# Hybrid block stack: delta rule, top-k sparse attention, forget-gate attention, MLPs

A Trainium2 kernel in raw Bass, and a series of changes to it. Each change is traced through the code, then its result is given.

Each engine runs its own program inside one `nc.Block()`, and phases are separated by `barrier`, in which four engines drain, add 1 to `phase_done` and wait for four times the phase count. In a projection segment the sync program loads weight blocks into two slots of `wraw`, ScalarE and GpSimd split them into high and low parts, TensorE multiplies, ScalarE empties PSUM and in many segments VectorE finishes the result; `lo_done`, `block_done`, `acc_free` and `post_done` order these steps. Attention runs twice through `att_loop`, first with the top-k mask and then with the forget-gate decay, as 2 by 4 iterations of `UN` = 10 score tiles. Within an iteration TensorE writes scores (`at_s`), VectorE takes row maxima (`at_mx`), ScalarE exponentiates (`at_p`), and the transposed probabilities meet the values. In the decay call `headrow` selects one row of `decay_row` for each head, and `at_row` tells TensorE that it is ready.

## The inputs

The reference program's inputs, by name, type and shape:

~~~text
x: float32 [1, 512, 1024]
meta_tokens: float32 [16, 1024]
norm1_w: float32 [1, 1024]
w_in: float32 [1, 1024, 9248]
dn_conv_w: float32 [1, 5, 3072]
A_log: float32 [1, 2, 8]
dt_bias: float32 [1, 2, 8]
dn_norm_w: float32 [1, 128]
sc_conv_w: float32 [1, 3, 1024]
w_branch_dn: float32 [1, 1024, 1024]
w_branch_sc: float32 [1, 1024, 1024]
w_out: float32 [1, 1024, 1024]
norm2_w: float32 [1, 1024]
w_gate_up: float32 [1, 1024, 5632]
w_down: float32 [1, 2816, 1024]
final_norm_w: float32 [1024]
meta_tokens_2: float32 [16, 1024]
attn_norm_2: float32 [2, 1024]
mlp_norm_2: float32 [2, 1024]
mlp_w1_2: float32 [2, 1024, 4096]
mlp_w2_2: float32 [2, 4096, 1024]
a_w_in_2: float32 [1, 1024, 2120]
a_q_gain_2: float32 [1, 64]
a_k_gain_2: float32 [1, 64]
a_w_out_2: float32 [1, 1024, 1024]
kv_norm_2: float32 [1024]
kv_w_2: float32 [1024, 2064]
kv_f_bias_2: float32 [16]
kv_k_gain_2: float32 [64]
b_w_q_2: float32 [1, 1024, 1024]
b_q_gain_2: float32 [1, 64]
b_w_out_2: float32 [1, 1024, 1024]
~~~

## The kernel

This version passes the check below. Parts that the changes do not touch are left out, as marked.

~~~python
from collections import namedtuple
import numpy as np
import concourse.bass as bass
from concourse import mybir
F32 = mybir.dt.float32
F32R = mybir.dt.float32r
ALU = mybir.AluOpType
ACT = mybir.ActivationFunctionType
AX = mybir.AxisListType
P = 128
DM = 1024
KT = DM // P
NMETA, SEQ = 16, 512
T = NMETA + SEQ
HT = T // 2
C = 106
NCH = -(-T // C)
TS = NCH * C
ROWS = [min(C, T - t * C) for t in range(NCH)]
ENDS = [min(C * (t + 1), T) for t in range(NCH)]
H1, NG, GH = 8, 2, 4
FF1 = 2816
FF1_PARTS = [8, 8, 6]
FF2_PARTS = [8, 8, 8, 8]
LEVELS = 7
TOPK = 128
NEG = -1.0e30
LOWEST = -3.0e38
EPS = 1.0e-6
Blk = namedtuple("Blk", "c i")
def num(b):
    return b.c + 2 * b.i
def slot(b):
    return b.c % 2
# ... lines 35 to 37 left out
def plan_segments():
# ... lines 39 to 43 left out
    add("ba", 2)
    add("qkv", 24)
    add("z", 8)
    add("sc", 24)
# ... lines 48 to 67 left out
SEGS, NB = plan_segments()
def wait(e, sem, value):
    if isinstance(value, int) and value <= 0:
        return
    e.wait_ge(sem, value)
def blocks(e, seg, body, first=0, last=0):
    pairs = seg.n // 2
    for i in range(first):
        for u in range(2):
            body(2 * i + u, u, Blk(seg.b0 + 2 * i + u, 0))
    if pairs - last > first:
        with e.Fori(first, pairs - last) as i:
            for u in range(2):
                body(i * 2 + u, u, Blk(seg.b0 + u, i))
# ... lines 82 to 92 left out
def build_program(nc, io, stop=None, nb=NB):
    w, out = io["w"], io["out"]
    base = 16512
    F = 4 * T
    at = {"x": base}
    def place(name, shape, dt, offset):
        return nc.alloc_sbuf_tensor_at(name, shape, dt, offset=offset)
    def region(start):
        pos = [start]
        def sb(name, shape, dt=F32):
            n = 4
            for s in shape[1:]:
                n *= s
            n = -(-n // 32) * 32
            off = pos[0]
            pos[0] += n
            return place(name, shape, dt, off)
        sb.pos = pos
        return sb
# ... lines 112 to 120 left out
    stage = keep("stage", [P, 2 * T])
    ident = keep("ident", [P, P])
    ones = keep("ones", [P, P])
    win128 = keep("win128", [P, 31])
# ... lines 125 to 202 left out
    pc = rsc("pc", [P, T + 2])
    bst = rsc("bst", [P, T])
    r2 = region(phase_at)
    pf = r2("pf", [P, 24 * T])
    vtok = r2("vtok", [C, NCH, DM])
    causal = r2("causal", [C, C])
    assert r2.pos[0] <= nc.sbuf_usable_end, r2.pos[0]
    rdsa = region(phase_at + 17 * F)
    wi = rdsa("wi", [8, T])
    bias = rdsa("bias", [C, NCH, T])
    assert rdsa.pos[0] <= phase_at + 24 * F
    rv = region(phase_at + 24 * F + NCH * 256 * 4)
    cossin = rv("cossin", [P, 2, T])
    rot = rv("rot", [P, P])
    wit = rv("wit", [C, NCH, 8])
    assert rv.pos[0] <= phase_at + 24 * F + NCH * DM * 4
    rt = region(a_at)
    qz = rt("qz", [P, 2, T])
    score = [rt(f"score{u}", [C, T]) for u in range(2)]
    prob = [rt(f"prob{u}", [C, T]) for u in range(2)]
    ptr = [rt(f"ptr{u}", [C, T]) for u in range(2)]
    otok = rt("otok", [C, NCH * P])
    headrow = rt("headrow", [16, 2, C])
    rowmax = rt("rowmax", [C, 2 * NCH])
    rowsum = rt("rowsum", [C, 2 * NCH])
    rowinv = rt("rowinv", [C, 2 * NCH])
    top8 = rt("top8", [C, NCH * 8])
    lfneg = rt("lfneg", [16, T])
    decay_row = lfneg
    cneg = rt("cneg", [16, T])
    assert rt.pos[0] <= b_at
    rtk = region(a_at)
    work = rtk("work", [C, NCH, T])
    ps = nc.alloc_psum_tensor("ps", [P, 8, 512], F32)
    SEMS = {}
    def sem(name):
        SEMS[name] = nc.alloc_semaphore(name)
# ... lines 240 to 244 left out
    post_done = sem("post_done")
    phase_done = sem("phase_done")
    const_in, const2_in, out_sent = sem("const_in"), sem("const2_in"), sem("out_sent")
    nsq, nused, nsum, nroot, nscaled, nhi, nlo = map(sem, (
        "norm_square", "norm_square_used", "norm_sum", "norm_root", "norm_scaled", "norm_hi", "norm_lo"))
# ... lines 250 to 277 left out
    def barrier(e, who):
        phases[who] += 1
        e.drain().then_inc(phase_done, 1)
        e.wait_ge(phase_done, 4 * phases[who])
    def bank(b, rows=P, n=HT, off=0):
        return ps[0:rows, b, off:off + n]
# ... lines 284 to 287 left out
    def tile_at(buf, m, n=T, off=0):
        step = TS if buf is qkv or buf is oacc else T
        return buf[:, bass.ds(m * step + off, n)]
    def load_weights(sp):
        def load(b):
            wait(sp, lo_done, num(b) - 1)
            sp.dma_start(wraw[:, slot(b) * DM:(slot(b) + 1) * DM],
                         w[bass.ds(num(b), 1)].rearrange("a p n -> (a p) n")).then_inc(raw_full[slot(b)], 16)
        load(Blk(0, 0))
        load(Blk(1, 0))
        with sp.Fori(1, nb // 2) as i:
            for u in range(2):
                src = w[bass.ds(sp.snap(i * 2 + u), 1)].rearrange("a p n -> (a p) n")
                sp.wait_ge(lo_done, i * 2 + (u - 1))
                sp.dma_start(wraw[:, u * DM:(u + 1) * DM], src).then_inc(raw_full[u], 16)
        if nb % 2:
            load(Blk(nb - 1, 0))
# ... lines 305 to 311 left out
    def split_lo(pool, b):
# ... lines 313 to 316 left out
        pool.tensor_tensor(wl[:, s * DM:(s + 1) * DM], wraw[:, s * DM:(s + 1) * DM],
                           wh[:, s * DM:(s + 1) * DM].bitcast(F32), ALU.subtract).then_inc(lo_done, 1)
    def products(pe, b, xh, xl, k):
        s = slot(b)
# ... lines 321 to 331 left out
    def pe_segment(pe, name, xh, xl):
        seg = SEGS[name]
        if name in ("ya", "yb", "wout") or name[:2] in ("dn", "do"):
            pe.wait_ge(post_done, before[name] + 2)
        blocks(pe, seg, lambda j, u, b: products(pe, b, xh, xl, seg.k), first=1 if seg.b0 == 0 else 0)
    def acc(b, rows=P):
        return pair_of(2 * slot(b), rows)
    def stage_at(u):
        return stage[:, u * T:(u + 1) * T]
    def pool_segment(pool, name):
        seg = SEGS[name]
        last = seg.b0 + seg.n == nb
        blocks(pool, seg, lambda j, u, b: split_lo(pool, nxt(b)), first=1 if seg.b0 == 0 else 0,
               last=1 if last else 0)
    def act_segment(act, name, out, func=ACT.Copy, posts=False, **more):
        seg = SEGS[name]
        last = seg.b0 + seg.n == nb
        if posts:
            act.wait_ge(post_done, before[name] + 2)
        def body(j, u, b):
            split_hi(act, nxt(b))
            act.wait_ge(block_done, num(b) + 1)
            if posts:
                act.wait_ge(post_done, before[name] + j + 1)
            act.activation(two(out(j, u)), acc(b), func, **more).then_inc(acc_free, 1)
        blocks(act, seg, body, last=1 if last else 0)
    def dve_segment(dve, name, post):
        seg = SEGS[name]
        def body(j, u, b):
            dve.wait_ge(acc_free, num(b) + 1)
            post(j, u).then_inc(post_done, 1)
        blocks(dve, seg, body)
# ... lines 364 to 367 left out
    def add_residual(dve):
        def post(j, u):
            return dve.tensor_tensor(tile_at(res, j), tile_at(res, j), stage_at(u), ALU.add)
        return post
    norms = {"pe": 0, "act": 0, "dve": 0, "pool": 0}
    applied = {"act": 0, "dve": 0, "pool": 0}
    def pe_norm(pe):
        k = norms["pe"]
        norms["pe"] += 1
        for m in range(KT):
            pe.wait_ge(nsq, KT * k + m + 1)
            for h in range(2):
                mm = pe.matmul(ps[:, 4 + h, 0:HT], ones[:, :], sq[m % 2][:, h * HT:(h + 1) * HT],
                               start=(m == 0), stop=(m == KT - 1))
            mm.then_inc(nused, 1)
        pe.drain().then_inc(nsum, 1)
# ... lines 384 to 393 left out
    def dve_norm(dve):
        k = norms["dve"]
        norms["dve"] += 1
        dve.wait_ge(nroot, k + 1)
        dve.reciprocal(rstd[:, :], rstd[:, :])
        dve.drain()
    def dve_norm_apply(dve, gi):
        a = applied["dve"]
        applied["dve"] += 1
        def scale(m, u):
            dve.wait_ge(nlo, KT * a + m + 1)
            dve.scalar_tensor_tensor(stage_at(u), tile_at(res, m), gains[:, bass.ds(m + gi * KT, 1)],
                                     rstd[:, :], ALU.mult, ALU.mult).then_inc(nscaled, 1)
        tiles(dve, KT, scale)
# ... lines 408 to 414 left out
    def pool_norm_apply(pool, xh, xl):
        a = applied["pool"]
        applied["pool"] += 1
        def lo(m, u):
            pool.wait_ge(nhi, KT * a + m + 1)
            pool.tensor_tensor(tile_at(xl, m), stage_at(u), tile_at(xh, m).bitcast(F32),
                               ALU.subtract).then_inc(nlo, 1)
        tiles(pool, KT, lo)
    heads = {"pe": [0, 0], "act": [0, 0], "dve": [0, 0]}
# ... lines 424 to 427 left out
    def pe_headnorm(pe, n, width):
        k, call = count_heads("pe", n)
        rows = 16
        if k:
            pe.wait_ge(happ, k + 2)
        for m in range(n):
            lhs = win128[:, 15 - m:31 - m] if width == P else win64[:, 14 - 2 * m:30 - 2 * m]
            pe.wait_ge(hsq, k + m + 1)
            for h in range(2):
                mm = pe.matmul(ps[0:rows, 4 + h, 0:HT], lhs, sq[m % 2][:, h * HT:(h + 1) * HT],
                               start=(m == 0), stop=(m == n - 1))
            mm.then_inc(hused, 1)
        pe.drain().then_inc(hsum, 1)
        pe.wait_ge(hiv, call + 1)
        for m in range(n):
            if width == P:
                lhs = ident[0:rows, m:m + 1].broadcast_to([rows, P])
            else:
                lhs = spread[:, m * P:(m + 1) * P]
            pe.wait_ge(happ, k + m + 1)
            for h in range(2):
                mm = pe.matmul(ps[:, 4 + 2 * (m % 2) + h, 0:HT], lhs, hinv[0:rows, h * HT:(h + 1) * HT],
                               start=True, stop=True)
            mm.then_inc(hbc, 1)
    def act_headnorm(act, buf, t0, n, width, scale):
# ... lines 453 to 459 left out
        act.activation(two(hroot[0:rows, :]), pair_of(4, rows), ACT.Sqrt, bias=eps[0:rows, 0:1],
                       scale=scale).then_inc(hrt, 1)
    def dve_headnorm(dve, buf, t0, n, width, gain, rowscale=None):
        k, call = count_heads("dve", n)
        rows = 16
# ... lines 465 to 479 left out
    def act_softplus(act, y):
# ... lines 481 to 483 left out
        act.drain()
        act.activation(sp[1][:, :], sp[0][:, :], ACT.Exp, scale=-1.0).then_inc(sp_exp, 1)
    def dve_softplus(dve, out_, y):
        softs["dve"] += 1
# ... lines 488 to 508 left out
    def act_qkv(act):
        def body(j, u, b):
            split_hi(act, nxt(b))
            act.wait_ge(block_done, num(b) + 1)
            act.wait_ge(conv_done, j + 1)
            act.activation(two(cpad[u][:, 2:2 + T]), acc(b), ACT.Copy).then_inc(acc_free, 1)
            if not isinstance(j, int) or j > 0:
                silu(j - 1, 1 - u)
        def silu(j, u):
            act.wait_ge(conv_done, j + 3)
            act.activation(tile_at(qkv, j), cout[u][:, :], ACT.Silu).then_inc(silu_done, 1)
        blocks(act, SEGS["qkv"], body, first=1)
        silu(23, 1)
# ... lines 522 to 527 left out
        def body(j, u, b):
            dve.wait_ge(acc_free, num(b) + 1)
            dve.wait_ge(silu_done, j + 1)
            o = cout[u][:, :]
            for k in range(5):
                tap = convw[:, bass.ds(j * 5 + k, 1)]
                if k == 0:
                    last = dve.tensor_scalar(o, cpad[u][:, 0:T], tap, None, ALU.mult)
                else:
                    dve.drain()
                    last = dve.scalar_tensor_tensor(o, cpad[u][:, k:k + T], tap, o, ALU.mult, ALU.add)
            last.then_inc(conv_done, 1)
        blocks(dve, SEGS["qkv"], body)
    def act_ba(act):
# ... lines 542 to 546 left out
        act.wait_ge(block_done, 2)
        act.activation(two(gdec[:, 0:T]), acc(b1, 16), ACT.Identity, bias=rowvec[:, 0:1]).then_inc(acc_free, 1)
    def dve_decay(dve):
        dve.memset(gdec[:, T:TS], 0.0)
# ... lines 551 to 555 left out
    CW = NCH * 8
# ... lines 557 to 602 left out
    L = LEVELS
    NPE, NACT, NDVE, NPOOL = 6 + 3 * L, 9 + L, 7 + 2 * L, 4 + L
# ... lines 605 to 614 left out
    def pe_delta(pe):
        for u in range(2):
            pe.sem_inc(dpe[u], 1)
        def body(g, c, n):
# ... lines 619 to 647 left out
            for u in range(2):
                d = delta[u]
                on(u, "pool", 4)
                on(u, "act", 5)
                products4(1, u, lambda sl: d["ob"][:, sl], lambda sl: ident[0:C, 0:C]).then_inc(dpe[u], 1)
            for lv in range(1, L):
                for u in range(2):
# ... lines 655 to 699 left out
    def pool_delta(pool):
# ... lines 701 to 703 left out
        def body(g, c, n):
            t0 = [pool.snap(chunk_of(u, c) * C) for u in range(2)]
            h0 = pool.snap(g * GH)
            for u in range(2):
                d = delta[u]
                pool.wait_ge(dact[u], n * NACT + 1)
                pool.tensor_tensor(heads4(d["grow"], C),
                                   scum[:, u, bass.ds(t0[u], C)].unsqueeze(1).broadcast_to([16, GH, C]),
                                   sel[:, u, bass.ds(g, 1), :].rearrange("p a r -> p (a r)").unsqueeze(2)
                                   .broadcast_to([16, GH, C]), ALU.mult).then_inc(dpool[u], 1)
            for u in range(2):
                pool.tensor_copy(heads4(delta[u]["qs"], C), q3[:, bass.ds(h0, GH), bass.ds(t0[u], C)]
# ... lines 716 to 747 left out
        def body(g, c, n):
            h0 = act.snap(g * GH)
            ccs = [act.snap(chunk_of(u, c)) for u in range(2)]
            t0 = [act.snap(ccs[u] * C) for u in range(2)]
            for u in range(2):
                for name, t in (("ks", 8), ("vs", 16)):
                    act.activation(heads4(delta[u][name], C), q3[:, bass.ds(h0 + t, GH), bass.ds(t0[u], C)],
                                   ACT.Copy).then_inc(dact[u], 1)
            for u in range(2):
                d = delta[u]
                act.wait_ge(dpe[u], n * NPE + 2)
                act.activation(d["qd"][:, :], ps[:, 4 * u + 3, 0:W4], ACT.Exp).then_inc(dact[u], 1)
            for u in range(2):
                d = delta[u]
                act.wait_ge(dpe[u], n * NPE + 3)
                act.activation(d["kt"][:, :], ps[0:C, 4 * u, :], ACT.Copy).then_inc(dact[u], 1)
                act.activation(d["vt"][:, :], ps[0:C, 4 * u + 1, :], ACT.Copy).then_inc(dact[u], 1)
            for u in range(2):
                d = delta[u]
                act.wait_ge(ddve[u], n * NDVE + 2)
                act.activation(d["dec"][:, :], d["dec"][:, :], ACT.Exp).then_inc(dact[u], 1)
            for lv in range(1, L):
                for u in range(2):
                    act.wait_ge(dpe[u], n * NPE + (4 + 3 * lv))
                    act.activation(delta[u]["pp"][:, :], ps[0:C, 4 * u, 0:W4], ACT.Copy).then_inc(dact[u], 1)
            for u in range(2):
                d = delta[u]
                act.wait_ge(dpe[u], n * NPE + (5 + 3 * L))
                for r in range(GH):
                    act.activation(d["vn"][:, r * P:(r + 1) * P], ps[0:C, 4 * u + 1, r * P:(r + 1) * P], ACT.Copy,
                                   scale=tok_b[:, bass.ds(ccs[u], 1), bass.ds(h0 + (8 * u + r), 1)]
                                   .rearrange("p a b -> p (a b)")).then_inc(dact[u], 1)
# ... lines 780 to 935 left out
    def dve_relu2(dve, name):
        def post(j, u):
            x = stage_at(u)
            dve.tensor_tensor(x, x, x, ALU.mult)
            dve.drain()
            return split_store(dve, xbh, xbl, j, x)
        dve_segment(dve, name, post)
# ... lines 943 to 952 left out
        def turn(m, u):
            pe.wait_ge(rope_dve, k + m + 1)
            for h in range(2):
                mm = pe.matmul(bank(4 + 2 * u + h), rot[:, :], tile_at(pf, m + t0, HT, h * HT),
                               start=True, stop=True)
            mm.then_inc(rope_pe, 1)
        tiles_odd(pe, n, turn)
    def dve_rope(dve, t0, n):
        k = ropes["dve"]
        ropes["dve"] += n
        def apply(m, u):
            x = tile_at(pf, m + t0)
            dve.drain()
            dve.wait_ge(rope_pe, k + m + 1)
            dve.tensor_tensor(x, x, cossin[:, 0, :], ALU.mult)
            dve.tensor_tensor(two(sq[u][:, :]), pair_of(4 + 2 * u), two(cossin[:, 1, :]), ALU.mult)
            dve.drain()
            dve.tensor_tensor(x, x, sq[u][:, :], ALU.add).then_inc(rope_dve, 1)
        tiles_odd(dve, n, apply)
    def act_vtok(act, t0, n, dst):
        k = vts["act"]
        vts["act"] += n
        def move(m, u):
            act.wait_ge(vt_pe, k + m + 1)
            act.activation(stage_at(u), tile_at(pf, m + t0), ACT.Copy).then_inc(vt_in, 1)
            act.wait_ge(vt_pe, k + m + 3)
            act.activation(dst[:, 0:4, bass.ds(m * P, P)],
# ... lines 980 to 994 left out
    IX = 2 * (NCH - 1)
# ... lines 996 to 998 left out
    def zero_halves(pool):
        pool.memset(qz[64:P, 0, :], 0.0)
        pool.memset(qz[0:64, 1, :], 0.0)
# ... lines 1002 to 1004 left out
    def pool_index(pool):
        def body(m):
            x = tile_at(pf, pool.snap(m + 12))
            pool.wait_ge(ix_pe, m * IX + 2)
            heads_apart(pool, x).then_inc(ix_q, 1)
        zero_halves(pool)
        index_loop(pool, body)
    def pe_index(pe):
        pe.sem_inc(ix_pe, 2)
        def body(m):
            pe.wait_ge(ix_q, m + 1)
            for k in range(IX):
                hh, t = divmod(k, NCH - 1)
                t += 1
                pe.wait_ge(ix_act, m * IX + (k + 1))
                for x, (o, c) in enumerate(pieces(ENDS[t])):
                    mm = pe.matmul(ps[0:ROWS[t], 2 * (k % 2) + x, 0:c], qz[:, hh, C * t:ENDS[t]],
                                   pf[:, 16 * T + o:16 * T + o + c], start=True, stop=True)
                mm.then_inc(ix_pe, 1)
# ... lines 1024 to 1028 left out
    def act_index(act):
        act.sem_inc(ix_act, 2)
        def body(m):
            for k in range(IX):
                n, rows = ENDS[k % (NCH - 1) + 1], ROWS[k % (NCH - 1) + 1]
                act.wait_ge(ix_pe, m * IX + (k + 3))
                act.wait_ge(ix_dve, m * IX + (k + 1))
                act.activation(as_psum(score[k % 2][0:rows, 0:n], n), psum_cols(2 * (k % 2), rows, n),
                               ACT.Relu).then_inc(ix_act, 1)
        index_loop(act, body)
    def rows_of(buf, t):
        return buf[0:ROWS[t], t, 0:ENDS[t]]
    def dve_index(dve):
        for t in range(1, NCH):
            dve.memset(rows_of(bias, t), 0.0)
        dve.sem_inc(ix_dve, 2)
        def body(m):
            for k in range(IX):
                hh, t = divmod(k, NCH - 1)
                t += 1
                if k % (NCH - 1) == 0:
                    dve.drain()
                    head = dve.snap(m * 2 + hh)
                dve.wait_ge(ix_act, m * IX + (k + 3))
                dve.scalar_tensor_tensor(rows_of(bias, t), score[k % 2][0:ROWS[t], 0:ENDS[t]],
                                         wit[0:ROWS[t], t, bass.ds(head, 1)], rows_of(bias, t),
                                         ALU.mult, ALU.add).then_inc(ix_dve, 1)
        index_loop(dve, body)
    def dve_topk(dve):
        dve.drain()
        for t in range(1, NCH):
            x = bias[0:ROWS[t], t, C * t:ENDS[t]]
            dve.scalar_tensor_tensor(x, causal[0:ROWS[t], 0:ROWS[t]], LOWEST / NEG, x, ALU.mult, ALU.add)
        dve.drain()
        for t in range(1, NCH):
            dve.tensor_copy(rows_of(work, t), rows_of(bias, t))
        dve.drain()
        with dve.Fori(0, TOPK // 8):
            for t in range(1, NCH):
                dve.max(top8[0:ROWS[t], 8 * t:8 * t + 8], rows_of(work, t))
            dve.drain()
            for t in range(1, NCH):
                dve.match_replace(rows_of(work, t), top8[0:ROWS[t], 8 * t:8 * t + 8], rows_of(work, t), LOWEST)
            dve.drain()
        for t in range(1, NCH):
            dve.tensor_tensor(rows_of(bias, t), rows_of(work, t), rows_of(bias, t), ALU.is_equal)
        dve.drain()
        for t in range(1, NCH):
            dve.tensor_scalar(rows_of(bias, t), rows_of(bias, t), NEG, None, ALU.mult)
        dve.tensor_copy(bias[:, 0, 0:C], causal[:, :])
    UN = 2 * NCH
    calls = {"pe": 0, "act": 0, "dve": 0, "pool": 0}
    def att_loop(e, who, body):
        call = calls[who]
        calls[who] += 1
        with e.Fori(0, 2) as a:
            with e.Fori(0, 4) as r:
                m = a * 4 + r
                body(a, m, m + 8 * call)
    def pool_attention(pool, fox):
        zero_halves(pool)
        pool.drain().then_inc(at_zero, 1)
        if not fox:
            calls["pool"] += 1
            return
        def body(a, m, g):
            for hh in range(2):
                head = pool.snap(m * 2 + hh)
                if hh == 0:
                    pool.wait_ge(at_s, g * UN + 2)
                pool.tensor_copy(headrow[:, hh, :], ident[0:16, bass.ds(head, 1)].broadcast_to([16, C])
                                 ).then_inc(at_row, 1)
        att_loop(pool, "pool", body)
    def pe_attention(pe, fox):
        v = vtok if fox else vt2
        if not fox:
            for ring in (at_s, at_pt, at_o):
                pe.sem_inc(ring, 2)
        def body(a, m, g):
            def scores(k):
                hh, t = divmod(k, NCH)
                rows = ROWS[t]
                if k >= 2:
                    pe.wait_ge(at_p, g * UN + (k - 1))
                kt_ = m if fox else a + 8
                for x, (o, c) in enumerate(pieces(ENDS[t])):
                    s = ps[0:rows, 2 * (k % 2) + x, 0:c]
                    pe.matmul(s, qz[:, hh, t * C:ENDS[t]], pf[:, bass.ds(kt_ * T + o, c)], start=True, stop=False)
                    if fox:
                        diagonal = o + c == ENDS[t]
                        mm = pe.matmul(s, headrow[:, hh, 0:rows], decay_row[:, o:o + c], start=False,
                                       stop=not diagonal)
                        if diagonal:
                            mm = pe.matmul(ps[0:rows, 2 * (k % 2) + x, c - rows:c], ident[0:rows, 0:rows],
                                           causal[0:rows, 0:rows], start=False, stop=True)
                    else:
                        mm = pe.matmul(s, ident[0:rows, 0:rows], bias[0:rows, t, o:o + c], start=False, stop=True)
                mm.then_inc(at_s, 1)
            def turn(k):
                t = k % NCH
                pe.wait_ge(at_p, g * UN + (k + 1))
                pe.wait_ge(at_pte, g * UN + (k + 1))
                rows = ROWS[t]
                for kb in range(t + 1):
                    mm = pe.transpose(ps[0:ROWS[kb], 4 + kb // 4, (kb % 4) * rows:(kb % 4 + 1) * rows],
                                      prob[k % 2][0:rows, kb * C:ENDS[kb]], ident[0:rows, 0:rows])
                mm.then_inc(at_pt, 1)
            def values(k):
                hh, t = divmod(k, NCH)
                pe.wait_ge(at_pte, g * UN + (k + 2))
                if k >= 2:
                    pe.wait_ge(at_oe, g * UN + (k - 1))
                rows = ROWS[t]
                for kb in range(t + 1):
                    mm = pe.matmul(ps[0:rows, 6 + k % 2, t * 64:(t + 1) * 64],
                                   ptr[k % 2][0:ROWS[kb], kb * rows:(kb + 1) * rows],
                                   v[0:ROWS[kb], kb, bass.ds((m if fox else a) * P + 64 * hh, 64)],
                                   start=(kb == 0), stop=(kb == t))
                mm.then_inc(at_o, 1)
            if fox:
                pe.wait_ge(at_row, m * 2 + 2)
            pe.wait_ge(at_q, g + 1)
            scores(0)
            scores(1)
            pe.wait_ge(at_of, g + 1)
            for k in range(UN):
                if k + 2 < UN:
                    scores(k + 2)
                turn(k)
                if k:
                    values(k - 1)
            values(UN - 1)
            pe.wait_ge(at_oe, g * UN + UN)
            for t in range(NCH):
                for x in range(2):
                    lo, hi = max(t * C, x * HT), min(ENDS[t], (x + 1) * HT)
                    if lo < hi:
                        rows = slice(lo - t * C, hi - t * C)
                        mm = pe.matmul(ps[:, 4 + x, lo - x * HT:hi - x * HT], otok[0:ROWS[t], t * P:(t + 1) * P],
                                       ident[0:ROWS[t], rows], start=True, stop=True)
            mm.then_inc(at_ot, 1)
        att_loop(pe, "pe", body)
    def act_attention(act, fox):
        if not fox:
            act.sem_inc(at_pte, 1)
        act.wait_ge(at_zero, 2 if fox else 1)
        def body(a, m, g):
            def exp(k):
                n, rows = ENDS[k % NCH], ROWS[k % NCH]
                act.wait_ge(at_mx, g * UN + (k + 1))
                act.wait_ge(at_pt, g * UN + (k + 1))
                act.activation(as_psum(prob[k % 2][0:rows, 0:n], n), psum_cols(2 * (k % 2), rows, n), ACT.Exp,
                               bias=rowmax[0:rows, k:k + 1], accum_out=rowsum[0:rows, k:k + 1]).then_inc(at_p, 1)
            def out(k):
                t = k % NCH
                n, rows = min(t + 1, 4) * ROWS[t], ROWS[t]
                act.wait_ge(at_pt, g * UN + (k + 3))
                act.wait_ge(at_o, g * UN + (k + 1))
                last = act.activation(ptr[k % 2][:, 0:n], ps[0:C, 4, 0:n], ACT.Copy)
                if t == 4:
                    last = act.activation(ptr[k % 2][0:rows, n:n + rows], ps[0:rows, 5, 0:rows], ACT.Copy)
                last.then_inc(at_pte, 1)
            x = tile_at(pf, act.snap(m + (16 if fox else 0)))
            act.wait_ge(at_s, g * UN + 2)
            act.activation(qz[0:64, 0, :], x[0:64], ACT.Copy)
            act.activation(qz[64:P, 1, :], x[64:P], ACT.Copy).then_inc(at_q, 1)
            exp(0)
            for k in range(UN):
                if k + 1 < UN:
                    exp(k + 1)
                out(k)
        att_loop(act, "act", body)
    def dve_attention(dve, fox):
        if not fox:
            dve.sem_inc(at_of, 1)
        def body(a, m, g):
            def top(k):
                n, rows = ENDS[k % NCH], ROWS[k % NCH]
                dve.wait_ge(at_s, g * UN + (k + 3))
                dve.tensor_reduce(rowmax[0:rows, k:k + 1], psum_cols(2 * (k % 2), rows, n),
                                  AX.X if n <= 512 else AX.XY, ALU.max, negate=True).then_inc(at_mx, 1)
            def out(k):
                hh, t = divmod(k, NCH)
                rows = ROWS[t]
                dve.wait_ge(at_o, g * UN + (k + 3))
                dve.reciprocal(rowinv[0:rows, k:k + 1], rowsum[0:rows, k:k + 1])
                dve.drain()
                dve.tensor_scalar(otok[0:rows, t * P + 64 * hh:t * P + 64 * hh + 64],
                                  ps[0:rows, 6 + k % 2, t * 64:(t + 1) * 64], rowinv[0:rows, k:k + 1], None,
                                  ALU.mult).then_inc(at_oe, 1)
            for k in range(UN):
                top(k)
                if k >= 2:
                    out(k - 2)
            out(UN - 2)
            out(UN - 1)
            dve.wait_ge(at_ot, g + 1)
            dve.tensor_scalar(two(tile_at(xbh, m)), pair_of(4), 1.0, None, ALU.mult)
            dve.drain()
            dve.tensor_tensor(two(tile_at(xbl, m)), pair_of(4), two(tile_at(xbh, m).bitcast(F32)),
                              ALU.subtract)
            dve.drain().then_inc(at_of, 1)
        att_loop(dve, "dve", body)
    def pe_wit(pe):
        for c in range(NCH):
            mm = pe.transpose(ps[0:ROWS[c], 0, c * 8:(c + 1) * 8], wi[:, c * C:ENDS[c]], ident[0:8, 0:8])
        mm.then_inc(wit_pe, 1)
    def act_wit(act):
# ... lines 1237 to 1239 left out
    def act_dsa(act):
        def body(j, u, b):
            split_hi(act, nxt(b))
            act.wait_ge(block_done, num(b) + 1)
            if isinstance(j, int) and j == 17:
                act.activation(two(wi[:, :]), acc(b, 8), ACT.Copy, scale=8 ** -0.5 * 64 ** -0.5).then_inc(acc_free, 1)
            else:
                act.activation(two(tile_at(pf, j)), acc(b), ACT.Copy).then_inc(acc_free, 1)
        blocks(act, SEGS["dsa"], body, last=1)
    def act_foxf(act):
        b = Blk(SEGS["foxf"].b0, 0)
        split_hi(act, nxt(b))
        act.wait_ge(block_done, num(b) + 1)
        act.activation(two(lfneg[:, :]), acc(b, 16), ACT.Copy).then_inc(acc_free, 1)
    def dve_forget(dve):
        dve.tensor_scalar(lfneg[:, :], lfneg[:, :], rowvec[:, 2:3], -1.0, ALU.add, ALU.mult)
        dve.drain()
        dve_softplus(dve, cneg[:, :], lfneg[:, :])
        dve.memset(sp[0][:, :], 1.0)
        dve.drain()
        dve.tensor_tensor_scan(lfneg[:, :], sp[0][:, :], cneg[:, :], 0.0, ALU.mult, ALU.add)
    def up(j, u):
        return stage_at(u)
    consts = (
        (res[:, :].rearrange("p (k t) -> p k t", t=T), io["x"].rearrange("k p t -> p k t")),
        (gains[:, :], io["gains"]), (headgain[:, 0:5], io["headgain"]), (rowvec[:, 0:4], io["rowvec"]),
        (ident[:, :], io["ident"]), (win128[:, :], io["win128"]), (win64[:, :], io["win64"]),
        (convw[:, :], io["convw"]), (scw[:, :], io["scw"]), (tri[:, :, :], io["tri"]),
        (masks[:, :, :, :], io["masks"]), (sel[:, :, :, :], io["sel"]))
    def loaded(e):
        e.wait_ge(const_in, 16 * len(consts))
    with nc.Block() as block:
        @block.tensor
        def _(pe):
            loaded(pe)
            for ring in (nused, hused, vt_pe):
                pe.sem_inc(ring, 2)
            pe.wait_ge(prep_dve_ones, 1)
            pe_norm(pe)
            barrier(pe, "pe")
            pe_segment(pe, "ba", xah, xal)
            pe_segment(pe, "qkv", xah, xal)
            if stop == "qkv": return
            pe_headnorm(pe, 16, P)
            barrier(pe, "pe")
            pe_prep(pe)
            barrier(pe, "pe")
            if stop == "prep": return
            pe_delta(pe)
            barrier(pe, "pe")
            if stop == "delta": return
            pe_headnorm(pe, 8, P)
            barrier(pe, "pe")
            pe_segment(pe, "z", xah, xal)
            pe_segment(pe, "sc", xah, xal)
            pe_segment(pe, "gates", xah, xal)
            pe_segment(pe, "ya", xbh, xbl)
            pe_segment(pe, "yb", xah, xal)
            pe_segment(pe, "wout", xbh, xbl)
            barrier(pe, "pe")
            if stop == "wout": return
            pe_norm(pe)
            barrier(pe, "pe")
            for p in range(len(FF1_PARTS)):
                pe_segment(pe, f"gu{p}", xah, xal)
                pe_segment(pe, f"dn{p}", xbh, xbl)
            barrier(pe, "pe")
            pe_norm(pe)
            barrier(pe, "pe")
            barrier(pe, "pe")
            if stop == "first": return
            pe_norm(pe)
            barrier(pe, "pe")
            pe_segment(pe, "dsa", xah, xal)
            barrier(pe, "pe")
            if stop == "dsaproj": return
            pe_headnorm(pe, 8, 64)
            pe_headnorm(pe, 2, 64)
            barrier(pe, "pe")
            pe_rope(pe, 0, 10)
            pe_rope(pe, 12, 5)
            barrier(pe, "pe")
            pe_vtok(pe, 2)
            pe_wit(pe)
            barrier(pe, "pe")
            if stop == "vtok": return
            pe_index(pe)
            barrier(pe, "pe")
            if stop == "index": return
            pe_attention(pe, False)
            barrier(pe, "pe")
            if stop == "dsa": return
            pe_segment(pe, "dsa_out", xbh, xbl)
            barrier(pe, "pe")
            pe_norm(pe)
            barrier(pe, "pe")
            for p in range(len(FF2_PARTS)):
                pe_segment(pe, f"up0_{p}", xah, xal)
                pe_segment(pe, f"down0_{p}", xbh, xbl)
            barrier(pe, "pe")
            if stop == "mlp0": return
            pe_norm(pe)
            barrier(pe, "pe")
# ... lines 1343 to 1350 left out
            barrier(pe, "pe")
            if stop == "foxprep": return
            pe_attention(pe, True)
            barrier(pe, "pe")
            if stop == "fox": return
            pe_segment(pe, "fox_out", xbh, xbl)
            barrier(pe, "pe")
# ... lines 1358 to 1469 left out
        def _(dve):
# ... lines 1471 to 1509 left out
            tiles(dve, KT, lambda m, u: dve.scalar_tensor_tensor(
                tile_at(res, m), tile_at(res, m), gains[:, bass.ds(m + 2 * KT, 1)], rstd[:, :],
                ALU.mult, ALU.mult))
            barrier(dve, "dve")
            barrier(dve, "dve")
            if stop == "first": return
            dve_norm(dve)
            dve_norm_apply(dve, 3)
            barrier(dve, "dve")
            barrier(dve, "dve")
            if stop == "dsaproj": return
            dve_headnorm(dve, pf, 0, 8, 64, headgain[:, 1:2])
            dve_headnorm(dve, pf, 8, 2, 64, headgain[:, 2:3])
            barrier(dve, "dve")
            dve_rope(dve, 0, 10)
            dve_rope(dve, 12, 5)
            barrier(dve, "dve")
            barrier(dve, "dve")
            if stop == "vtok": return
            dve_index(dve)
            dve_topk(dve)
            barrier(dve, "dve")
            if stop == "index": return
            dve_attention(dve, False)
            barrier(dve, "dve")
            if stop == "dsa": return
            dve_segment(dve, "dsa_out", add_residual(dve))
            barrier(dve, "dve")
            dve_norm(dve)
            dve_norm_apply(dve, 4)
            barrier(dve, "dve")
            for p in range(len(FF2_PARTS)):
                dve_relu2(dve, f"up0_{p}")
                dve_segment(dve, f"down0_{p}", add_residual(dve))
            barrier(dve, "dve")
            if stop == "mlp0": return
            dve_norm(dve)
            dve_norm_apply(dve, 5)
            dve_norm_apply(dve, 6)
            barrier(dve, "dve")
            barrier(dve, "dve")
            dve_forget(dve)
            dve_headnorm(dve, pf, 0, 8, 64, headgain[:, 3:4])
            dve_headnorm(dve, pf, 16, 8, 64, headgain[:, 4:5])
            barrier(dve, "dve")
            barrier(dve, "dve")
            if stop == "foxprep": return
            dve_attention(dve, True)
            barrier(dve, "dve")
            if stop == "fox": return
            dve_segment(dve, "fox_out", add_residual(dve))
            barrier(dve, "dve")
            dve_norm(dve)
            dve_norm_apply(dve, 7)
            barrier(dve, "dve")
            for p in range(len(FF2_PARTS)):
# ... lines 1566 to 1569 left out
        def _(pool):
            pool.sem_inc(nlo, 2)
            pool_norm_apply(pool, xah, xal)
            split_lo(pool, Blk(0, 0))
            barrier(pool, "pool")
            pool_segment(pool, "ba")
            pool_segment(pool, "qkv")
            if stop == "qkv": return
            barrier(pool, "pool")
            barrier(pool, "pool")
            if stop == "prep": return
            pool_delta(pool)
            barrier(pool, "pool")
            if stop == "delta": return
            barrier(pool, "pool")
            for name in ("z", "sc", "gates", "ya", "yb", "wout"):
                pool_segment(pool, name)
            barrier(pool, "pool")
            if stop == "wout": return
            pool_norm_apply(pool, xah, xal)
            barrier(pool, "pool")
            for p in range(len(FF1_PARTS)):
                pool_segment(pool, f"gu{p}")
                pool_segment(pool, f"dn{p}")
            barrier(pool, "pool")
            barrier(pool, "pool")
            barrier(pool, "pool")
            if stop == "first": return
            pool_norm_apply(pool, xah, xal)
            barrier(pool, "pool")
            pool_segment(pool, "dsa")
            barrier(pool, "pool")
            if stop == "dsaproj": return
            barrier(pool, "pool")
            barrier(pool, "pool")
            barrier(pool, "pool")
            if stop == "vtok": return
            pool_index(pool)
            barrier(pool, "pool")
            if stop == "index": return
            pool_attention(pool, False)
            barrier(pool, "pool")
            if stop == "dsa": return
            pool_segment(pool, "dsa_out")
            barrier(pool, "pool")
            pool_norm_apply(pool, xah, xal)
            barrier(pool, "pool")
            for p in range(len(FF2_PARTS)):
                pool_segment(pool, f"up0_{p}")
                pool_segment(pool, f"down0_{p}")
            barrier(pool, "pool")
            if stop == "mlp0": return
            pool_norm_apply(pool, xah, xal)
            pool_norm_apply(pool, xbh, xbl)
            barrier(pool, "pool")
            pool_segment(pool, "foxkv")
            pool_segment(pool, "foxf")
            pool_segment(pool, "foxq")
            barrier(pool, "pool")
            barrier(pool, "pool")
            barrier(pool, "pool")
            if stop == "foxprep": return
            pool_attention(pool, True)
            barrier(pool, "pool")
            if stop == "fox": return
            pool_segment(pool, "fox_out")
            barrier(pool, "pool")
            pool_norm_apply(pool, xah, xal)
            barrier(pool, "pool")
            for p in range(len(FF2_PARTS)):
                pool_segment(pool, f"up1_{p}")
                pool_segment(pool, f"down1_{p}")
            barrier(pool, "pool")
        @block.sync
        def _(sp):
            for dst, src in consts:
                sp.dma_start(dst, src).then_inc(const_in, 16)
            load_weights(sp)
            if stop is not None: sp.wait_ge(phase_done, 4 * phases["pe"]); [sp.dma_start(io["d_" + n], eval(n)).then_inc(out_sent, 16) for n in () if 0]; k = 0
            for n, v in (dict(vtok=[("pf17", pf[:, 0:17 * T])], index=[("bias%d" % t, rows_of(bias, t)) for t in range(NCH)]).get(stop, []) if stop else []): k += 16; sp.dma_start(io[n], v).then_inc(out_sent, 16)
            if stop is not None: sp.wait_ge(out_sent, k) if k else 0; return
            sp.wait_ge(phase_done, 4 * phases["pe"])
            sp.dma_start(out.rearrange("k p t -> p k t"),
                         res[:, :].rearrange("p (k t) -> p k t", t=T)[:, :, NMETA:T]).then_inc(out_sent, 16)
            sp.wait_ge(out_sent, 16)
def constants():
    f = np.float32
    ident = np.eye(P, dtype=f)
    win128 = np.zeros((P, 31), f)
    win128[:, 15] = 1
    win64 = np.zeros((P, 30), f)
    win64[0:64, 14] = 1
    win64[64:128, 15] = 1
    s, i = np.arange(C)[:, None], np.arange(C)[None, :]
    tri = np.stack([s <= i, s >= i], 1).astype(f)
    masks = np.zeros((C, 2, LEVELS, C), f)
# ... lines 1666 to 1679 left out
    cossin = np.stack([np.tile(np.cos(ang).T, (4, 1)), np.tile(np.sin(ang).T, (4, 1))], 1).astype(f)
# ... lines 1681 to 1750 left out
def kernel(**inputs):
# ... lines 1752 to 1755 left out
    for name, v in lay_inputs(inputs).items():
        arrays[f"in_{name}"] = v
        io[name] = nc.dram_tensor(f"in_{name}", v.shape, mybir.dt.from_np(v.dtype), kind="ExternalInput").ap()
    io["out"] = nc.dram_tensor("out", (KT, P, SEQ), F32, kind="ExternalOutput").ap()
# ... lines 1760 to 1763 left out
~~~

## The check

Each version is built for the chip and then run in the instruction-level simulator with its race detector on. The run must end, and the outputs must be finite and agree with the reference within bounds. A version can fail by a data race (a PSUM bank conflict among them), a semaphore race, a deadlock, NaN or inf, wrong values, a read of memory that it has not written, or a refusal by the build. The simulator fills memory that was never written with NaN and refuses most reads of bytes that still belong to an earlier tile.

## Change 1, to the kernel above

~~~diff
--- before.py
+++ after.py
@@ -4,6 +4,7 @@
 from concourse import mybir
 F32 = mybir.dt.float32
 F32R = mybir.dt.float32r
+BF16 = mybir.dt.bfloat16
 ALU = mybir.AluOpType
 ACT = mybir.ActivationFunctionType
 AX = mybir.AxisListType
@@ -22,6 +23,7 @@
 FF1 = 2816
 FF1_PARTS = [8, 8, 6]
 FF2_PARTS = [8, 8, 8, 8]
+PARTS = 80
 LEVELS = 7
 TOPK = 128
 NEG = -1.0e30
@@ -100,7 +102,7 @@
     def region(start):
         pos = [start]
         def sb(name, shape, dt=F32):
-            n = 4
+            n = 2 if dt == BF16 else 4
             for s in shape[1:]:
                 n *= s
             n = -(-n // 32) * 32
@@ -206,6 +208,8 @@
     pf = r2("pf", [P, 24 * T])
     vtok = r2("vtok", [C, NCH, DM])
     causal = r2("causal", [C, C])
+    mask16 = r2("mask16", [C, NCH, T], BF16)
+    ident16 = r2("ident16", [P, C], BF16)
     assert r2.pos[0] <= nc.sbuf_usable_end, r2.pos[0]
     rdsa = region(phase_at + 17 * F)
     wi = rdsa("wi", [8, T])
@@ -222,13 +226,13 @@
     prob = [rt(f"prob{u}", [C, T]) for u in range(2)]
     ptr = [rt(f"ptr{u}", [C, T]) for u in range(2)]
     otok = rt("otok", [C, NCH * P])
-    headrow = rt("headrow", [16, 2, C])
+    headrow = rt("headrow", [PARTS, 2, C], BF16)
+    decay_row = rt("decay_row", [PARTS, T], BF16)
     rowmax = rt("rowmax", [C, 2 * NCH])
     rowsum = rt("rowsum", [C, 2 * NCH])
     rowinv = rt("rowinv", [C, 2 * NCH])
     top8 = rt("top8", [C, NCH * 8])
     lfneg = rt("lfneg", [16, T])
-    decay_row = lfneg
     cneg = rt("cneg", [16, T])
     assert rt.pos[0] <= b_at
     rtk = region(a_at)
@@ -1074,8 +1078,9 @@
             dve.tensor_tensor(rows_of(bias, t), rows_of(work, t), rows_of(bias, t), ALU.is_equal)
         dve.drain()
         for t in range(1, NCH):
-            dve.tensor_scalar(rows_of(bias, t), rows_of(bias, t), NEG, None, ALU.mult)
-        dve.tensor_copy(bias[:, 0, 0:C], causal[:, :])
+            dve.tensor_scalar(rows_of(mask16, t), rows_of(bias, t), NEG, None, ALU.mult)
+        dve.tensor_copy(mask16[:, 0, 0:C], causal[:, :])
+        dve.tensor_copy(ident16[:, :], ident[:, 0:C])
     UN = 2 * NCH
     calls = {"pe": 0, "act": 0, "dve": 0, "pool": 0}
     def att_loop(e, who, body):
@@ -1085,20 +1090,9 @@
             with e.Fori(0, 4) as r:
                 m = a * 4 + r
                 body(a, m, m + 8 * call)
-    def pool_attention(pool, fox):
+    def pool_attention(pool):
         zero_halves(pool)
         pool.drain().then_inc(at_zero, 1)
-        if not fox:
-            calls["pool"] += 1
-            return
-        def body(a, m, g):
-            for hh in range(2):
-                head = pool.snap(m * 2 + hh)
-                if hh == 0:
-                    pool.wait_ge(at_s, g * UN + 2)
-                pool.tensor_copy(headrow[:, hh, :], ident[0:16, bass.ds(head, 1)].broadcast_to([16, C])
-                                 ).then_inc(at_row, 1)
-        att_loop(pool, "pool", body)
     def pe_attention(pe, fox):
         v = vtok if fox else vt2
         if not fox:
@@ -1119,10 +1113,11 @@
                         mm = pe.matmul(s, headrow[:, hh, 0:rows], decay_row[:, o:o + c], start=False,
                                        stop=not diagonal)
                         if diagonal:
-                            mm = pe.matmul(ps[0:rows, 2 * (k % 2) + x, c - rows:c], ident[0:rows, 0:rows],
-                                           causal[0:rows, 0:rows], start=False, stop=True)
+                            mm = pe.matmul(ps[0:rows, 2 * (k % 2) + x, c - rows:c], ident16[0:rows, 0:rows],
+                                           mask16[0:rows, 0, 0:rows], start=False, stop=True)
                     else:
-                        mm = pe.matmul(s, ident[0:rows, 0:rows], bias[0:rows, t, o:o + c], start=False, stop=True)
+                        mm = pe.matmul(s, ident16[0:rows, 0:rows], mask16[0:rows, t, o:o + c], start=False,
+                                       stop=True)
                 mm.then_inc(at_s, 1)
             def turn(k):
                 t = k % NCH
@@ -1146,7 +1141,7 @@
                                    start=(kb == 0), stop=(kb == t))
                 mm.then_inc(at_o, 1)
             if fox:
-                pe.wait_ge(at_row, m * 2 + 2)
+                pe.wait_ge(at_row, m + 1)
             pe.wait_ge(at_q, g + 1)
             scores(0)
             scores(1)
@@ -1201,6 +1196,9 @@
     def dve_attention(dve, fox):
         if not fox:
             dve.sem_inc(at_of, 1)
+        else:
+            dve.memset(headrow[:, :, :], 0.0)
+            dve.drain()
         def body(a, m, g):
             def top(k):
                 n, rows = ENDS[k % NCH], ROWS[k % NCH]
@@ -1216,6 +1214,14 @@
                 dve.tensor_scalar(otok[0:rows, t * P + 64 * hh:t * P + 64 * hh + 64],
                                   ps[0:rows, 6 + k % 2, t * 64:(t + 1) * 64], rowinv[0:rows, k:k + 1], None,
                                   ALU.mult).then_inc(at_oe, 1)
+            if fox:
+                heads_ = [dve.snap(m * 2 + hh) for hh in range(2)]
+                dve.wait_ge(at_s, g * UN + 2)
+                for hh in range(2):
+                    for part in range(3):
+                        last = dve.tensor_copy(headrow[32 * part:32 * part + 16, hh, :],
+                                               ident[0:16, bass.ds(heads_[hh], 1)].broadcast_to([16, C]))
+                last.then_inc(at_row, 1)
             for k in range(UN):
                 top(k)
                 if k >= 2:
@@ -1258,6 +1264,14 @@
         dve.memset(sp[0][:, :], 1.0)
         dve.drain()
         dve.tensor_tensor_scan(lfneg[:, :], sp[0][:, :], cneg[:, :], 0.0, ALU.mult, ALU.add)
+        dve.memset(decay_row[:, :], 0.0)
+        for part in range(3):
+            dve.drain()
+            rows = slice(32 * part, 32 * part + 16)
+            dve.tensor_copy(decay_row[rows, :], lfneg[:, :])
+            dve.drain()
+            if part < 2:
+                dve.tensor_tensor(lfneg[:, :], lfneg[:, :], decay_row[rows, :], ALU.subtract)
     def up(j, u):
         return stage_at(u)
     consts = (
@@ -1607,7 +1621,7 @@
             pool_index(pool)
             barrier(pool, "pool")
             if stop == "index": return
-            pool_attention(pool, False)
+            pool_attention(pool)
             barrier(pool, "pool")
             if stop == "dsa": return
             pool_segment(pool, "dsa_out")
@@ -1629,7 +1643,7 @@
             barrier(pool, "pool")
             barrier(pool, "pool")
             if stop == "foxprep": return
-            pool_attention(pool, True)
+            pool_attention(pool)
             barrier(pool, "pool")
             if stop == "fox": return
             pool_segment(pool, "fox_out")
~~~

The change gives the attention mask, identity, `headrow` and `decay_row` bfloat16 storage, splits the decay into three parts, and moves the `headrow` writes from `pool_attention` to `dve_attention`. Two things are to be checked: whether the parts built in `dve_forget` from operands on different start partitions sum to `lfneg` within bounds, and whether `at_s` and `at_row` order each `headrow` write against the matmuls reading it.

`decay_row` is zeroed over 80 rows. Each pass of `for part in range(3)` copies `lfneg` into 16 rows from 0, 32 or 64, and the first two passes subtract that copy from fp32 `lfneg`. A bf16 part carries eight significant bits, so three cover fp32's 24. `headrow` is zeroed, then holds a one in row `head` of each group, so the 80-row matmul adds the three parts. The second subtract reads from partitions 0 and 32; the Trainium skill's VectorE page has such an instruction hang only with a later one that no wait or drain separates, and `dve.drain()` opens the next pass. The sum holds.

`at_s` starts at 2 and gains 10 per iteration, so `dve.wait_ge(at_s, g * UN + 2)` passes once every earlier score has completed. Of six copies only the last increments `at_row`. Its output starts in another quadrant than its predecessor's, so by that page it starts only when earlier Vector instructions have finished. `pe.wait_ge(at_row, m + 1)` covers all six, and with VectorE's wait for `at_s` both directions are ordered.

Verdict: it passes the check.

Result: the version passed the check.

## Change 2, on top of change 1

~~~diff
--- before.py
+++ after.py
@@ -1090,9 +1090,24 @@
             with e.Fori(0, 4) as r:
                 m = a * 4 + r
                 body(a, m, m + 8 * call)
-    def pool_attention(pool):
+    def pool_attention(pool, fox):
         zero_halves(pool)
+        if fox:
+            pool.memset(headrow[:, :, :], 0.0)
         pool.drain().then_inc(at_zero, 1)
+        if not fox:
+            calls["pool"] += 1
+            return
+        def body(a, m, g):
+            for hh in range(2):
+                head = pool.snap(m * 2 + hh)
+                if hh == 0:
+                    pool.wait_ge(at_s, g * UN + 2)
+                for part in range(3):
+                    last = pool.tensor_copy(headrow[32 * part:32 * part + 16, hh, :],
+                                            ident[0:16, bass.ds(head, 1)].broadcast_to([16, C]))
+                last.then_inc(at_row, 1)
+        att_loop(pool, "pool", body)
     def pe_attention(pe, fox):
         v = vtok if fox else vt2
         if not fox:
@@ -1293,15 +1308,12 @@
             barrier(pe, "pe")
             pe_segment(pe, "ba", xah, xal)
             pe_segment(pe, "qkv", xah, xal)
-            if stop == "qkv": return
             pe_headnorm(pe, 16, P)
             barrier(pe, "pe")
             pe_prep(pe)
             barrier(pe, "pe")
-            if stop == "prep": return
             pe_delta(pe)
             barrier(pe, "pe")
-            if stop == "delta": return
             pe_headnorm(pe, 8, P)
             barrier(pe, "pe")
             pe_segment(pe, "z", xah, xal)
@@ -1311,7 +1323,6 @@
             pe_segment(pe, "yb", xah, xal)
             pe_segment(pe, "wout", xbh, xbl)
             barrier(pe, "pe")
-            if stop == "wout": return
             pe_norm(pe)
             barrier(pe, "pe")
             for p in range(len(FF1_PARTS)):
@@ -1321,12 +1332,10 @@
             pe_norm(pe)
             barrier(pe, "pe")
             barrier(pe, "pe")
-            if stop == "first": return
             pe_norm(pe)
             barrier(pe, "pe")
             pe_segment(pe, "dsa", xah, xal)
             barrier(pe, "pe")
-            if stop == "dsaproj": return
             pe_headnorm(pe, 8, 64)
             pe_headnorm(pe, 2, 64)
             barrier(pe, "pe")
@@ -1336,13 +1345,10 @@
             pe_vtok(pe, 2)
             pe_wit(pe)
             barrier(pe, "pe")
-            if stop == "vtok": return
             pe_index(pe)
             barrier(pe, "pe")
-            if stop == "index": return
             pe_attention(pe, False)
             barrier(pe, "pe")
-            if stop == "dsa": return
             pe_segment(pe, "dsa_out", xbh, xbl)
             barrier(pe, "pe")
             pe_norm(pe)
@@ -1621,7 +1627,7 @@
             pool_index(pool)
             barrier(pool, "pool")
             if stop == "index": return
-            pool_attention(pool)
+            pool_attention(pool, False)
             barrier(pool, "pool")
             if stop == "dsa": return
             pool_segment(pool, "dsa_out")
@@ -1643,7 +1649,7 @@
             barrier(pool, "pool")
             barrier(pool, "pool")
             if stop == "foxprep": return
-            pool_attention(pool)
+            pool_attention(pool, True)
             barrier(pool, "pool")
             if stop == "fox": return
             pool_segment(pool, "fox_out")
~~~

The change adds a `headrow` memset and three-part copy loop to `pool_attention`, keeps those in `dve_attention`, and drops the tensor engine's early returns up to "dsa". Two things are to be checked: whether all `headrow` writes are ordered against each other and against the matmuls that read it, and whether `at_row` reaching `m + 1` means every `headrow` copy for that `m` is complete.

`pool_attention(pool, True)` issues three memsets: `qz[64:P, 0, :]`, `qz[0:64, 1, :]`, then `pool.memset(headrow[:, :, :], 0.0)` over partitions 0 to 79. The only `pool.drain()` follows the third. Q7 cores take 16 partitions each from an instruction's first partition, so partitions 64 to 79 fall to core 0 in the first memset and to core 4 in the third. The `qz` memsets, 64 partitions each, give core 4 no share. The Trainium skill's GPSIMD page states that consecutive Pool instructions do not synchronise the cores, so core 4 can write these 16 partitions while core 0 still does. The bytes differ, but two cores writing the same 16 partitions at the same time can corrupt data, which makes this a data race between Pool instructions.

Per `m`, Pool adds 2 to `at_row` and VectorE adds 1. At `m` = 0 the value 1 can arrive after Pool's copies for `hh` = 0 alone, so `pe.wait_ge(at_row, m + 1)` does not cover the rest. No semaphore orders the two engines' `headrow` writes either. These faults are real, but the Pool hazard already stands when Pool's `headrow` memset issues, before Pool's copy loop.

Verdict: it fails with a data race.

Result: the version failed with a data race.

~~~text
RaceCondition: Serialization hazard (Pool instruction with Q7 core 0 writing SBUF partitions 64-79 then Pool instruction with Q7 core 4 writing SBUF partitions 64-79): the earlier instruction is Pool instruction #571 and engine Pool is only synchronized with Pool instructions through #570 when the current instruction issues; two Q7 cores both reading, or both writing, the same 16 SBUF partitions at the same time can corrupt data and hang the Pool engine (seen on trn2 hardware). Make the Pool engine wait for the earlier instruction's completion before it issues the current one.
Earlier instruction:
I-12345 :  PL Memset wait:S[phase_done]>=96 out=[dt.float32@qz_147_set+67584:[[1056, 64], [1, 528]]] mode=Const constant=0 
Current instruction:
I-12347 :  PL Memset out=[dt.bfloat16@headrow_155_set:[[212, 80], [1, 212]]] mode=Const constant=0 
~~~

## Change 3, on top of change 1

~~~diff
--- before.py
+++ after.py
@@ -1141,7 +1141,7 @@
                                    start=(kb == 0), stop=(kb == t))
                 mm.then_inc(at_o, 1)
             if fox:
-                pe.wait_ge(at_row, m + 1)
+                pe.wait_ge(at_row, m * 2 + 2)
             pe.wait_ge(at_q, g + 1)
             scores(0)
             scores(1)
~~~

The change raises the value of `at_row` for which `pe_attention` waits before a fox iteration's scores from `m + 1` to `m * 2 + 2`. Two things are to be checked: whether the increments issued in `dve_attention` bring `at_row` to that value before iteration `m` needs it, and whether the vector engine's wait for `at_s` at `g * UN + 2` can be met without scores that this wait holds back.

In `dve_attention` the line `last.then_inc(at_row, 1)` stands after both loops over `hh` and `part`, so six copies give one increment per iteration. `at_row` has no other increment in the attention code: `pool_attention` ends at its drain. After VectorE's copies for iteration `m` the semaphore is `m + 1`. TensorE now waits for `m * 2 + 2`, which at `m` = 0 is 2 against 1. The second increment belongs to iteration 1.

VectorE's own wait at `m` = 0 has `g` = 8 and asks `at_s` for 82. The top-k call left 2 + 8 * 10 = 82, so this wait passes and the copies run. Next comes `top(0)`, which waits for `g * UN + 3` = 83. The increment to 83 is from `scores(0)`, which TensorE issues only after its `at_row` wait.

The circle closes: TensorE needs VectorE's iteration 1, VectorE cannot leave iteration 0 without `scores(0)`, and TensorE holds `scores(0)` back. ScalarE stops in `exp(0)`, waiting for `at_mx` from `top(0)`. The program deadlocks in the first fox iteration.

Verdict: it deadlocks.

Result: the version deadlocked.

~~~text
DeadlockException: Deadlock detected!
simulate(): machine quiescent with 6 timeline(s) still parked — deadlock:
  Core 0: DVE waits for PE, PE waits for DVE.
  The program has branches, so an instruction said to be still to come may never run.
  Core 0: DVE is stuck at I-11011 (TensorReduce, kernel.py:1206): att_scores (Sem154) is 82 and must be >= 83. PE I-4638 (Matmult, kernel.py:1116) would add 1, but comes 4 instructions after I-4628, where PE is stuck; 9 more instructions would add to it.
  Core 0: PE is stuck at I-4628 (RegisterAlu, just before kernel.py:1110): att_head_row (Sem152) is 1 and must be >= 2. DVE I-11007 (TensorCopy, kernel.py:1222) adds 1 on each pass of its loop, and DVE is stuck in that loop at I-11011.
[cut]
~~~

## Change 4, on top of change 1

~~~diff
--- before.py
+++ after.py
@@ -1196,9 +1196,6 @@
     def dve_attention(dve, fox):
         if not fox:
             dve.sem_inc(at_of, 1)
-        else:
-            dve.memset(headrow[:, :, :], 0.0)
-            dve.drain()
         def body(a, m, g):
             def top(k):
                 n, rows = ENDS[k % NCH], ROWS[k % NCH]
~~~

The change removes the memset of `headrow` and the drain after it from the start of `dve_attention` in the fox call. Two things are to be checked: whether all 80 rows of `headrow` that the decay matmul contracts hold written, finite values, and whether the first `tensor_copy` into `headrow` remains ordered after every earlier access to those bytes.

`headrow` is `[PARTS, 2, C]` with `PARTS = 80`, and the decay matmul takes `headrow[:, hh, 0:rows]`, so it contracts 80 partitions. The remaining `headrow` writes in `dve_attention` are copies to `headrow[32 * part:32 * part + 16, hh, :]` for three parts: rows 0 to 15, 32 to 47 and 64 to 79, which is 48 rows. Rows 16 to 31 and 48 to 63 were covered only by the deleted memset, and `zero_halves` writes `qz` alone. `headrow` lies in `region(a_at)`, space that is placed over more than once, as `rtk = region(a_at)` shows. The matmul therefore reads 32 rows that were never written as `headrow`.

The first copy still follows the barrier before `dve_attention(dve, True)`, in which all four compute engines drain, and `dve.wait_ge(at_s, g * UN + 2)`. Its order against earlier accesses holds.

The zero rows of `decay_row` do not excuse the read. On a chip they cancel only finite leftovers, since zero times NaN or infinity is NaN; the simulator refuses the read itself, at the first `scores(0)` of the fox call.

Verdict: it reads memory that it has not written, or goes out of bounds.

Result: the version read memory that it had not written, or went out of bounds.

~~~text
RuntimeError: Attempt to read data for sbuf tensor headrow_155 (id: 112) accessed memory that's potentially conflicting with
  - xal_51 (line 101, 
~~~
